# A change to a kernel

A Trainium2 kernel in raw Bass. Each change is traced through the code before it is run; then its result is given, and at the end why.

## The inputs

From the reference program:

~~~python
D_MODEL = 1024
BATCH = 1
SEQ = 1024
DEPTH = 1
DEC_BATCH = 8
DEC_SEQ = 16
PAST_LEN = 1024
CHUNK = 64
Q_BLOCK = 2 * CHUNK
N_HEADS = 16
HEAD_DIM = D_MODEL // N_HEADS
ATT_W = N_HEADS * HEAD_DIM
D_RNN = D_MODEL
RNN_BLOCKS = 16
RNN_BW = D_RNN // RNN_BLOCKS
CONV_W = 4
RG_C = 8.0
D_FF = ((8 * D_MODEL // 3 + 255) // 256) * 256
N_BRANCH = 2
N_MOD = 9
MACARON_W = 0.5
EPS = 1e-6
FGT_BIAS_INIT = 3.0
IN_COLS = 2 * D_RNN + 3 * ATT_W + N_HEADS + N_BRANCH * D_MODEL
IN_SPLITS = (D_RNN, 2 * D_RNN, 2 * D_RNN + ATT_W, 2 * D_RNN + 2 * ATT_W, 2 * D_RNN + 3 * ATT_W, 2 * D_RNN + 3 * ATT_W + N_HEADS, 2 * D_RNN + 3 * ATT_W + N_HEADS + D_MODEL)
kernel_name = 'hybrid_rglru_fox_macaron_stream_step'
~~~

The reference program's inputs, by name, type and shape:

~~~text
x_prompt: float32 [1, 1024, 1024]
x_sample: float32 [8, 16, 1024]
cache_k: float32 [1, 8, 1024, 16, 64]
cache_v: float32 [1, 8, 1024, 16, 64]
cache_logf: float32 [1, 8, 1024, 16]
state_conv: float32 [1, 8, 3, 1024]
state_rglru: float32 [1, 8, 1024]
c_prompt: float32 [1, 1024]
c_sample: float32 [8, 1024]
w_ada: float32 [1, 1024, 9216]
b_ada: float32 [1, 9216]
ffn1_norm: float32 [1, 1024]
ffn1_w1: float32 [1, 1024, 2816]
ffn1_w3: float32 [1, 1024, 2816]
ffn1_w2: float32 [1, 2816, 1024]
mix_norm: float32 [1, 1024]
w_in: float32 [1, 1024, 7184]
b_fgt: float32 [1, 16]
conv_w: float32 [1, 4, 1024]
conv_b: float32 [1, 1024]
rg_wa: float32 [1, 16, 64, 64]
rg_ba: float32 [1, 1024]
rg_wx: float32 [1, 16, 64, 64]
rg_bx: float32 [1, 1024]
rg_lam: float32 [1, 1024]
w_br_rnn: float32 [1, 1024, 1024]
w_br_att: float32 [1, 1024, 1024]
w_out: float32 [1, 1024, 1024]
ffn2_norm: float32 [1, 1024]
ffn2_w1: float32 [1, 1024, 2816]
ffn2_w3: float32 [1, 1024, 2816]
ffn2_w2: float32 [1, 2816, 1024]
final_norm: float32 [1024]
w_ada_f: float32 [1024, 2048]
b_ada_f: float32 [2048]
~~~

## The kernel

This version passes the check below. Parts that the changes do not touch are left out, as marked.

~~~python
import numpy as np
from contextlib import ExitStack
import concourse.bass as bass
from concourse import mybir
F32 = mybir.dt.float32
F32R = mybir.dt.float32r
ALU = mybir.AluOpType
ACT = mybir.ActivationFunctionType
AX = mybir.AxisListType
D = 1024
TP, SB, ST = 1024, 8, 16
TS = SB * ST
T = TP + TS
PAST = 1024
H, HD = 16, 64
KT = D // 128
CH = 384
# ... lines 18 to 21 left out
NMOD = 11
NSEQ = 1 + SB
# ... lines 24 to 26 left out
CREDIT = 4
ds = bass.ds
def tokens_of(chunk):
    return slice(chunk * CH, (chunk + 1) * CH)
def build(nc, a, o):
    with ExitStack() as ctx:
        program(nc, ctx, a, o)
def program(nc, ctx, a, o):
    def sb(stack, name, shape, dt=F32):
        return stack.enter_context(nc.sbuf_tensor(name, shape, dt))
    S = {}
    def sem(name):
        if name not in S:
            S[name] = ctx.enter_context(nc.semaphore(name))
# ... lines 41 to 46 stand in the diff
    w_hi = [sb(ctx, f"w_hi{n}", [128, 2048], F32R) for n in range(2)]
    w_lo = [sb(ctx, f"w_lo{n}", [128, 2048], F32R) for n in range(2)]
    mods = sb(ctx, "mods", [128, NMOD, KT, NSEQ])
# ... lines 50 to 56 stand in the diff
    states = sb(ctx, "states", [128, KT, 36])
    sp4 = sb(ctx, "sp4", [128, KT])
    lam_t = [sb(ctx, f"lam_t{n}", [128, KT]) for n in range(4)]
    past_last = sb(ctx, "past_last", [128, 1])
    tiny_col = sb(ctx, "tiny_col", [128, 1])
    wait_mark = sb(ctx, "wait_mark", [1, 2])
    b_fgt_col = sb(ctx, "b_fgt_col", [H, 1])
    wfl_hi = sb(ctx, "wfl_hi", [128, KT, H], F32R)
    wfl_lo = sb(ctx, "wfl_lo", [128, KT, H], F32R)
    new_logf = sb(ctx, "new_logf", [128, ST])
    new_f = sb(ctx, "new_f", [128, ST])
    ident_r = sb(ctx, "ident_r", [128, 128], F32R)
    causal_r = sb(ctx, "causal_r", [128, 128], F32R)
    pick_r = sb(ctx, "pick_r", [ST, 128], F32R)
    G_FFN1, G_MIX, G_FFN2, G_FINAL, G_CONVW, G_CONVB, G_BA, G_BX, G_LAM = (
        88, 96, 104, 112, 120, 152, 160, 168, 176)
    set2 = ExitStack()
    w_hi.append(sb(set2, "w_hi2", [128, 2048], F32R))
    w_lo.append(sb(set2, "w_lo2", [128, 2048], F32R))
    xs = ExitStack()
    x = sb(xs, "x", [128, KT, T])
    setup = ExitStack()
# ... lines 79 to 86 stand in the diff
    past_rows = sb(setup, "past_rows", [128, PAST // 128, SB * H])
    setup.close()
    normf = ExitStack()
    xn = [sb(normf, f"xn{n}", [128, KT, CH]) for n in range(2)]
    inv = sb(normf, "inv", [128, CH])
    normf.close()
    ffnf = ExitStack()
# ... lines 94 to 106 left out
    st = [sb(projf, f"st{n}", [128, T]) for n in range(2)]
# ... lines 108 to 152 left out
    satf.close()
    zf = ExitStack()
    zt = [sb(zf, f"z{n}", [128, T]) for n in range(3)]
    gb_t = [sb(zf, "gb_t0", [128, CH])]
    zpad = sb(zf, "zpad", [128, 4096 - 3 * T - CH])
    x2 = sb(zf, "x_again", [128, KT, T])
# ... lines 159 to 180 stand in the diff
    OUT_RAWS = (BRA_RAWS[0] + 2, BRA_RAWS[1] + 2)
    FFN2_RAWS = (OUT_RAWS[0] + 2, OUT_RAWS[1] + 2)
    def load_block(eng, block, slot, source):
        raw, ago, _, _ = slot
        eng.wait_ge(sem("w_lo_done"), block - ago + 1 + CREDIT)
        eng.dma_start(w_raw[raw][:].rearrange("p (k n) -> p k n", n=source.shape[-1]), source).then_inc(
            sem(f"w_raw_loaded{raw}"), 16)
    def split_hi(eng, block, slot, loads_before):
        raw, _, st, ago = slot
        eng.wait_ge(sem(f"w_raw_loaded{raw}"), 16 * (loads_before + 1))
        eng.wait_ge(sem("w_used"), block - ago + 1 + CREDIT)
        eng.activation(w_hi[st][:], w_raw[raw][:], ACT.Copy).then_inc(sem("w_hi_done"), 1)
    def split_lo(eng, block, slot):
        raw, _, st, _ = slot
        eng.wait_ge(sem("w_hi_done"), block + 1)
        eng.tensor_tensor(w_lo[st][:], w_raw[raw][:], w_hi[st][:].bitcast(F32), ALU.subtract).then_inc(
            sem("w_lo_done"), 1)
    def wait_block(eng, block):
        eng.wait_ge(sem("w_lo_done"), block + 1 + CREDIT)
    def mm3(eng, out, whi, wlo, ahi, alo, first, last, opens=None):
# ... lines 201 to 203 left out
        eng.matmul(out, whi, alo, start=False, stop=False)
        return eng.matmul(out, wlo, ahi, start=False, stop=last)
    def wcols(st, tile):
        h = w_hi[st][:].rearrange("p (k n) -> p k n", n=256)
        l = w_lo[st][:].rearrange("p (k n) -> p k n", n=256)
# ... lines 209 to 214 stand in the diff
        return nc.dram_tensor(name, shape, F32, kind="Internal").ap()
    x_dram = scratch("x_spill", [128, KT * T])
    q_dram, k_dram, a_dram, ga_dram, gb_dram, z1_dram = (
        scratch(name, [D, T]) for name in ("q_t", "k_t", "a_t", "gate_a_t", "gate_b_t", "z1_t"))
    bias_dram = scratch("prompt_bias", [H, TP])
    past_dram = scratch("sample_bias", [SB * H, PAST + ST])
    COL_XR, COL_GR, COL_Q, COL_K, COL_V, COL_FL = (D * n for n in range(6))
    COL_GA, COL_GB = COL_FL + H, COL_FL + H + D
    def minus_sums(eng, out, logf, initial):
        return eng.tensor_tensor_scan(out, ones[0:out.shape[0], 0:1].to_broadcast(list(out.shape)), logf, initial,
# ... lines 225 to 229 left out
    def log1p_vector(eng, tiles, name, e_ready):
# ... lines 231 to 233 left out
        eng.tensor_scalar(u, e, 1.0, None, ALU.add).then_inc(dve, 1)
        eng.wait_ge(dve, 1)
        eng.tensor_scalar(d, u, -1.0, None, ALU.add).then_inc(dve, 1)
# ... lines 237 to 239 left out
        eng.tensor_tensor(d, d, flag, ALU.add).then_inc(dve, 1)
# ... lines 241 to 243 left out
        eng.tensor_tensor(u, u, flag, ALU.add).then_inc(dve, 1)
# ... lines 245 to 249 left out
    def setup_sync(eng):
        for n in range(2):
            rows = (["b_ada", "b_ada_f"], ["ffn1_norm", "mix_norm", "ffn2_norm", "final_norm", "conv_w",
                                           "conv_b", "rg_ba", "rg_bx", "rg_lam"])[n]
            at = 0
            for name in rows:
# ... lines 256 to 258 left out
                     3: lambda v: v.rearrange("l w (r c) -> (l w r) c", c=128)}[len(v.shape)](v)
                eng.dma_start(vec_rows[n][at:at + v.shape[0], :], v).then_inc(sem("vec_loaded"), 16)
                at += v.shape[0]
# ... lines 262 to 273 stand in the diff
            eng.dma_start(state_rows[1 + n][:], conv_src[96 * n:96 * n + 96, :]).then_inc(sem("state_loaded"), 16)
        eng.dma_start(wfl_raw[:], kview(a["w_in"][0])[:, :, COL_FL:COL_FL + H]).then_inc(sem("fl_loaded"), 16)
# ... lines 276 to 290 stand in the diff
        eng.sem_inc(sem("ri_moved"), 2)
        for n in range(2):
            eng.sem_inc(sem(f"tok_stored{n}"), 16)
            eng.sem_inc(sem(f"st_stored{n}"), 16)
            eng.sem_inc(sem(f"a_stored{n}"), 16)
# ... lines 296 to 302 stand in the diff
        eng.wait_ge(sem("const"), CONSTS + 2)
        eng.activation(causal_r[:], mask_f[:], ACT.Copy).then_inc(sem("const_split"), 1)
        eng.wait_ge(sem("const"), CONSTS + 4)
        eng.activation(pick_r[:], mask_f[0:ST, :], ACT.Copy).then_inc(sem("const_split"), 1)
        eng.wait_ge(sem("fl_loaded"), 32)
        eng.activation(wfl_hi[:], wfl_raw[:], ACT.Copy).then_inc(sem("const_split"), 1)
        eng.wait_ge(sem("params_ready"), 1)
        eng.activation(lam_t[0][:], params[:, G_LAM:G_LAM + KT], ACT.Abs).then_inc(sem("lam_act"), 1)
# ... lines 311 to 333 stand in the diff
                          pattern=[[-1, 128]], channel_multiplier=1).then_inc(sem("const"), 1)
        eng.wait_ge(sem("const_split"), 2)
        eng.memset(mask_f[0:ST, :], 0.0).then_inc(sem("const"), 1)
        eng.wait_ge(sem("const"), CONSTS + 3)
# ... lines 338 to 350 stand in the diff
        eng.transpose(ps[6][:, 88:184], vec_rows[1][:], ident[0:96, 0:96]).then_inc(sem("setup_turned"), 1)
        eng.wait_ge(sem("c_act"), 1)
        for k in range(KT):
            last = eng.transpose(ps[4][:, NSEQ * k:NSEQ * k + NSEQ], c_rows[:, 128 * k:128 * k + 128],
                                 ident[0:NSEQ, 0:NSEQ])
        last.then_inc(sem("setup_turned"), 1)
        def turn_x(slot, tile, loads):
            eng.wait_ge(sem(f"x_rows_loaded{slot}"), 16 * loads)
            for half in range(2):
                eng.wait_ge(sem("x_moved"), tile * 2 + half + 1)
                for k in range(4):
# ... lines 362 to 370 stand in the diff
        for n in range(2):
            last = eng.transpose(ps[7][:, 64 + 96 * n:160 + 96 * n], state_rows[1 + n][:], ident[0:96, 0:96])
        last.then_inc(sem("states_turned"), 1)
        eng.wait_ge(sem("past_loaded"), 16 * SB)
        for half in range(2):
            eng.wait_ge(sem("bank7_moved"), half + 1)
# ... lines 377 to 403 stand in the diff
        for name in ("u_free", "y_free"):
# ... lines 405 to 421 stand in the diff
        eng.tensor_copy(conv_state[:], ps[7][:, 64:256]).then_inc(sem("bank7_moved"), 1)
        past_f = past_rows[:].rearrange("p k n -> p (k n)")
        for half in range(2):
            eng.wait_ge(sem("states_turned"), half + 2)
            eng.wait_ge(sem("bank7_moved"), half + 1)
            minus_sums(eng, past_f[:, 512 * half:512 * half + 512], ps[7], past_f[:, 511:512] if half else 0.0).then_inc(sem("bank7_moved"), 1)
        eng.wait_ge(sem("bank7_moved"), 3)
# ... lines 429 to 431 left out
        eng.tensor_tensor(wfl_lo[:], wfl_raw[:], wfl_hi[:].bitcast(F32), ALU.subtract).then_inc(sem("fl_w_lo"), 1)
        log1p_vector(eng, [t[:] for t in lam_t], "lam", 2)
        eng.tensor_scalar(lam_t[1][:], params[:, G_LAM:G_LAM + KT], -1.0, 0.0, ALU.mult, ALU.max).then_inc(sem("lam_dve"), 1)
        eng.wait_ge(sem("lam_dve"), LOG1P_STEPS + 1)
# ... lines 436 to 451 stand in the diff
                                     ALU.add, ALU.mult).then_inc(sem("mod_final"), 1)
        for m, half in ((2, 0.5), (5, 1.0), (8, 0.5)):
            eng.tensor_scalar(mods[:, m], mods[:, m], 1.0, half, ALU.add, ALU.mult).then_inc(sem("mod_final"), 1)
    def seq_bc(mod, k0=0, k1=KT):
        return mods[:, mod, k0:k1, 1:NSEQ].unsqueeze(3).to_broadcast([128, k1 - k0, SB, ST])
# ... lines 457 to 459 left out
            eng.wait_ge(sem("sq_ready"), g + 1)
# ... lines 461 to 465 left out
    def norm_scalar(eng, n, x_ready):
        for c in range(NC):
# ... lines 468 to 472 left out
            eng.activation(xn[c % 2][:], x[:, :, tokens_of(c)], ACT.Square).then_inc(sem("sq_ready"), 1)
# ... lines 474 to 476 left out
    def norm_hi(eng, g, c):
# ... lines 478 to 480 left out
        eng.activation(inv[:], ps[6 + c % 2][:, 0:CH], ACT.Sqrt, scale=1.0 / D, bias=eps_col[:]).then_inc(sem("rms_ready"), 1)
        eng.wait_ge(sem("h_ready"), g + 1)
        eng.activation(acts_hi[:, :, tokens_of(c)], xn[c % 2][:], ACT.Copy).then_inc(sem("h_hi"), 1)
    def norm_vector(eng, n):
        mod = (0, 3, 6)[n]
        if n == 0:
            eng.wait_ge(sem("mod_final"), 7)
        for c in range(NC):
# ... lines 489 to 498 left out
            eng.tensor_tensor(acts_lo[:, :, tokens_of(c)], h[:], acts_hi[:, :, tokens_of(c)].bitcast(F32),
                              ALU.subtract).then_inc(sem("h_lo"), 1)
# ... lines 501 to 521 left out
    def ffn_tensor(eng, f):
        block0 = (B_FFN1, B_FFN2)[f]
        with eng.Fori(0, FF_PAIRS) as i:
            it = f * FF_PAIRS + i
            for c in range(NC):
                for t in range(2):
                    n = 2 * c + t
                    g = it * 6 + n
                    eng.wait_ge(sem("u_free"), g - 2 + 1 + CREDIT)
# ... lines 531 to 534 left out
                    for which, bank in ((0, 2 * (n % 2)), (1, 2 * (n % 2) + 1)):
                        whi, wlo = wcols(FFN_SLOTS[which][2], t)
                        for k in range(KT):
                            opens = sem("w_used") if (n, which, k) == (0, 0, 0) else None
                            last = mm3(eng, ps[bank][:, 0:CH], whi[k], wlo[k], acts_hi[:, k, tokens_of(c)],
                                       acts_lo[:, k, tokens_of(c)], k == 0, k == KT - 1, opens)
                        if (n, which) == (5, 0):
                            last.then_inc(sem("w_used"), 1)
# ... lines 543 to 546 left out
            for c in range(NC):
                eng.wait_ge(sem("u_lo_done"), it * 6 + 2 * c + 2)
                for d in range(KT):
                    eng.wait_ge(sem("y_free"), it * 24 + c * 8 + d - 4 + 1 + CREDIT)
                    for t in range(2):
                        opens = sem("w_used") if (c, d, t) == (0, 0, 0) else None
# ... lines 553 to 556 left out
    def ffn_scalar(eng, f):
        block0, raws = ((B_FFN1, FFN1_RAWS), (B_FFN2, FFN2_RAWS))[f]
        eng.wait_ge(sem("h_lo"), NC * (0, 2)[f] + NC)
        with eng.Fori(0, FF_PAIRS) as i:
# ... lines 561 to 564 left out
            for n in range(6):
# ... lines 566 to 568 left out
                eng.wait_ge(sem("u_free"), g - 2 + 1 + CREDIT)
                eng.activation(gated[n % 2][:], ps[2 * (n % 2)][:, 0:CH], ACT.Silu).then_inc(sem("gated_ready"), 1)
                eng.wait_ge(sem("u_free"), g + 1 + CREDIT)
                eng.activation(u_hi[:, t, tokens_of(c)], u_f[n % 2][:], ACT.Copy).then_inc(sem("u_hi_done"), 1)
    def ffn_gpsimd(eng, f):
        block0 = (B_FFN1, B_FFN2)[f]
        with eng.Fori(0, FF_PAIRS) as i:
# ... lines 576 to 578 left out
            for n in range(6):
                c, t = n // 2, n % 2
                eng.wait_ge(sem("u_hi_done"), it * 6 + n + 1)
                eng.tensor_tensor(u_lo[:, t, tokens_of(c)], u_f[n % 2][:], u_hi[:, t, tokens_of(c)].bitcast(F32),
                                  ALU.subtract).then_inc(sem("u_lo_done"), 1)
# ... lines 584 to 606 left out
        last = eng.scalar_tensor_tensor(xt[:, d, t0:t0 + cp], bank[:, 0:cp], mods[:, gate, d, 0:1],
                                        xt[:, d, t0:t0 + cp], ALU.mult, ALU.add)
# ... lines 609 to 616 left out
            eng.wait_ge(sem("sq_ready"), g + 1)
# ... lines 618 to 638 left out
            eng.activation(xf[:], x[:, :, tokens_of(c)], ACT.Square).then_inc(sem("sq_ready"), 1)
# ... lines 640 to 743 left out
                                   sem("w_used") if (n, k) == (0, 0) else None)
# ... lines 745 to 768 left out
    def proj_scalar(eng):
# ... lines 770 to 781 left out
        def body(i, first):
            for j in range(7):
                for n in range(6):
# ... lines 785 to 790 left out
                    bank = ps[n][:, 0:CH]
# ... lines 792 to 804 left out
                    else:
# ... lines 806 to 810 left out
                        if c == NC - 1 and j != V:
                            eng.wait_ge(sem("proj_free"), g + 1 + 6)
                            dst = {Q: q_dram, K: k_dram, GA: ga_dram, GB: gb_dram}[j]
                            eng.dma_start(dst[ds(tile * 128, 128), :], st[t][:]).then_inc(sem(f"st_stored{t}"), 16)
# ... lines 815 to 823 left out
                    if (j, n) == (GA, 0):
                        for u in range(2):
                            eng.wait_ge(sem("rnn_done"), i * 2 + u + 1 + 2)
                            eng.dma_start(a_dram[ds(i * 256 + u * 128, 128), :], gl[u][:]).then_inc(sem(f"a_stored{u}"), 16)
# ... lines 828 to 830 left out
    def move_tokens(eng, i, j, n):
# ... lines 832 to 834 left out
        slot = n % 2
        eng.wait_ge(sem("tok_turned"), e + 1)
        eng.wait_ge(sem(f"tok_stored{slot}"), ((i * 2 + which) * 4 + TOK_BEFORE[n] + 1) * 16)
        eng.activation(tok[slot][:], ps[6 + slot][:, 0:CH].rearrange("p (m d) -> p m d", m=3), ACT.Copy).then_inc(sem("tok_moved"), 1)
# ... lines 839 to 843 left out
        eng.dma_start(prompt[:, 3 * c:3 * c + m1, cols], tok[slot][:, 0:m1, :]).then_inc(sem(f"tok_stored{slot}"), 16)
        if c == NC - 1:
            sample = o[name + "_sample"][0].rearrange("s t h d -> (s t) (h d)")
            eng.dma_start(sample[:, cols], tok[slot][:, 2, :]).then_inc(sem(f"tok_stored{slot}"), 16)
# ... lines 848 to 861 left out
    def forget_out(eng):
        eng.wait_ge(sem("bias_ready"), 1)
        eng.dma_start(bias_dram, rt[0][0:H, 0:TP]).then_inc(sem("bias_stored"), 16)
        eng.wait_ge(sem("lft_ready"), 1)
        eng.dma_start(o["logf_prompt"][0, 0].rearrange("(m p) h -> p m h", p=128), lft[:, 0:TP // 128, :]).then_inc(sem("logf_stored"), 16)
        eng.dma_start(o["logf_sample"][0].rearrange("s t h -> (s t) h"), lft[:, TP // 128, :]).then_inc(sem("logf_stored"), 16)
# ... lines 868 to 872 left out
    class Steps:
        def __init__(self, eng, name, base):
            self.eng, self.sem, self.base, self.n = eng, sem(name), base, 0
# ... lines 876 to 878 left out
        def settle(self):
            self.eng.wait_ge(self.sem, self.base + self.n)
    RNN_STEPS = 2 * 21
    def proj_vector(eng):
        eng.sem_inc(sem("rnn_done"), 2)
# ... lines 884 to 889 left out
        eng.tensor_tensor(it[1][0:H, :], it[1][0:H, :], rt[0][0:H, :], ALU.subtract).then_inc(sem("fl_done"), 1)
        eng.wait_ge(sem("fl_done"), 1)
        minus_sums(eng, rt[0][0:H, 0:TP], it[1][0:H, 0:TP], 0.0).then_inc(sem("bias_ready"), 1)
        def body(i, first):
# ... lines 894 to 920 left out
            for t in range(2):
# ... lines 922 to 944 left out
                eng.tensor_copy(states[:, ds(tile, 1), 28:36], xc[t][:, TP + ST - 1:T:ST].unsqueeze(1)).then_inc(sem("states_ready"), 1)
# ... lines 946 to 949 left out
        with eng.Fori(1, N_IT) as i:
            body(i, False)
    G_BRR = 42 * N_IT
    def brr_sync(eng):
# ... lines 954 to 956 left out
        w = kview(a["w_br_rnn"][0])
        def gate_in(j, t):
            if j == 0:
# ... lines 960 to 966 stand in the diff
        load_block(eng, B_BRR, BRR_SLOTS[0], w[:, :, 0:256])
        gate_in(0, 0)
        gate_in(0, 1)
        load_block(eng, B_BRR + 1, BRR_SLOTS[1], w[:, :, 256:512])
        for j in range(4):
            if j < 2:
                load_block(eng, B_BRR + j + 2, BRR_SLOTS[j + 2], w[:, :, 256 * j + 512:256 * j + 768])
# ... lines 974 to 981 left out
        eng.dma_start(past_dram[:, PAST:PAST + ST], new_f[:]).then_inc(sem("past_stored"), 16)
# ... lines 983 to 987 left out
    def brr_tensor(eng):
        for j in range(4):
            for n in range(6):
# ... lines 991 to 1001 left out
                for k in range(KT):
                    last = mm3(eng, ps[n][:, 0:CH], whi[k], wlo[k], acts_hi[:, k, tokens_of(c)],
                               acts_lo[:, k, tokens_of(c)], k == 0, k == KT - 1,
                               sem("w_used") if (n, k) == (0, 0) else None)
# ... lines 1006 to 1013 left out
            if j == 2:
                eng.wait_ge(sem("lf16_loaded"), 16)
                eng.wait_ge(sem("state_out_ready"), 2)
                eng.transpose(ps[6][:, 0:ST], lf16[:], ident[0:ST, 0:ST]).then_inc(sem("lf16_turned"), 1)
    def brr_scalar(eng):
        eng.wait_ge(sem("a_loaded"), 16)
        eng.wait_ge(sem("proj_full"), G_BRR)
        for c in range(NC):
            eng.activation(acts_hi[:, :, tokens_of(c)], a_stage[:, :, tokens_of(c)], ACT.Copy).then_inc(sem("a_hi"), 1)
# ... lines 1023 to 1026 left out
        for half in range(2):
            eng.activation(state_out[:, 512 * half:512 * half + 512], ps[6 + half][0:36, :], ACT.Copy).then_inc(sem("state_out_ready"), 1)
    def brr_gpsimd(eng):
        for j in range(1, 4):
            split_lo(eng, B_BRR + j, BRR_SLOTS[j])
    def brr_vector(eng):
        for c in range(NC):
            eng.wait_ge(sem("a_hi"), c + 1)
            eng.tensor_tensor(acts_lo[:, :, tokens_of(c)], a_stage[:, :, tokens_of(c)],
                              acts_hi[:, :, tokens_of(c)].bitcast(F32), ALU.subtract).then_inc(sem("a_lo"), 1)
        for j in range(4):
            for n in range(6):
# ... lines 1039 to 1045 stand in the diff
                eng.tensor_copy(new_logf[:], ps[6][:, 0:ST]).then_inc(sem("lf16_moved"), 1)
                eng.wait_ge(sem("lf16_moved"), 1)
                minus_sums(eng, new_f[:], new_logf[:], past_last[:]).then_inc(sem("new_f_ready"), 1)
    PAIRS = H // 2
    STEPS = 16
    def att_sync(eng):
# ... lines 1052 to 1055 left out
        eng.wait_ge(sem("past_stored"), 32)
        v_rows = o["v_prompt"][0, 0].rearrange("(m p) h d -> p m (h d)", p=128)
        with eng.Fori(0, PAIRS) as i:
            for hh in range(2):
                hd = i * 2 + hh
                eng.wait_ge(sem("pa_split"), hd + 1)
                for half in range(2):
                    rows = slice(64 * half, 64 * half + 64)
                    eng.dma_start(kf[rows, :], k_dram[ds(i * 128 + hh * 64, 64), 0:TP]).then_inc(sem("kq_loaded"), 16)
                    eng.dma_start(qf[rows, :], q_dram[ds(i * 128 + hh * 64, 64), 0:TP]).then_inc(sem("kq_loaded"), 16)
                eng.wait_ge(sem("pa_max"), i * 16 + 8 * hh + 8)
                eng.dma_start(kbias[hh][:], bias_dram[ds(hd, 1), :].to_broadcast([128, TP])).then_inc(sem(f"kbias_loaded{hh}"), 16)
                eng.wait_ge(sem("pa_pv"), i * 16 + 8 * hh + 8)
                eng.dma_start(vh[hh][:], v_rows[:, :, ds(hd * 64, 64)]).then_inc(sem(f"vh_loaded{hh}"), 16)
    def att_tensor(eng):
        eng.sem_inc(sem("pa_s"), 16)
        eng.sem_inc(sem("pa_pv"), 16)
# ... lines 1073 to 1138 left out
    def att_scalar(eng):
        eng.sem_inc(sem("pa_c4"), 1)
# ... lines 1141 to 1162 left out
    def att_gpsimd(eng):
        eng.sem_inc(sem("pa_split"), 1)
        def body(i, hh):
            hd = i * 2 + hh
            eng.wait_ge(sem("pa_hi"), hd + 1)
            eng.tensor_tensor(k_lo[hh][:], kf[:], k_hi[hh][:].bitcast(F32), ALU.subtract).then_inc(sem("pa_k_lo"), 1)
            eng.wait_ge(sem("pa_k_lo"), hd + 1)
            low = slice(64, 128)
            eng.tensor_tensor(q_hl[hh][low, :], qf[low, :], q_hl[hh][low, :].bitcast(F32), ALU.subtract).then_inc(sem("pa_split"), 1)
# ... lines 1172 to 1174 left out
    def att_vector(eng):
        eng.sem_inc(sem("pa_max"), 16)
        eng.sem_inc(sem("pa_c5"), 1)
        eng.sem_inc(sem("pa_out"), 2)
        eng.sem_inc(sem("pa_turned_in"), 1)
        with eng.Fori(0, PAIRS) as i:
            def maxima(k):
# ... lines 1182 to 1188 left out
                eng.tensor_tensor_reduce(pr[k % 4][:, 0:keys], psum[:, 1024 * (k % 2):1024 * (k % 2) + keys],
                                         kbias[hh][:, 0:keys], 1.0, -3e38, ALU.add, ALU.max, st_[:, 0:1]).then_inc(sem("pa_max"), 1)
# ... lines 1191 to 1215 left out
            for bk in range(2):
                cols = slice(512 * bk, 512 * bk + 512)
                hi = acts_hi[:, ds(i, 1), cols].rearrange("p o t -> p (o t)")
                lo = acts_lo[:, ds(i, 1), cols].rearrange("p o t -> p (o t)")
# ... lines 1220 to 1255 left out
    def sat_tensor(eng):
# ... lines 1257 to 1259 left out
        def scores(b, g):
            u = b * 2 + g
            base = 1536 * g
# ... lines 1263 to 1286 left out
        def finish(b, g):
            u = b * 2 + g
            base = 1536 * g
# ... lines 1290 to 1313 left out
    def sat_scalar(eng):
        eng.sem_inc(sem("sa_kev6"), 1)
        def stage(vb, vg, ub, ug):
# ... lines 1317 to 1327 left out
            if ub is not None:
                u = ub * 2 + ug
                base = 1536 * ug
# ... lines 1331 to 1334 left out
                eng.activation(spT[0:ST, NEWK, :], psum[0:ST, base + 1024:base + 1152], ACT.Copy).then_inc(sem("sa_pe2"), 1)
# ... lines 1336 to 1341 left out
    def sat_vector(eng):
        eng.sem_inc(sem("sa_kev7"), 1)
        eng.sem_inc(sem("sa_out"), 2)
# ... lines 1345 to 1347 left out
        def stage(vb, vg, ub, ug):
            for p in range(4):
# ... lines 1350 to 1358 left out
                if p == 0:
                    eng.wait_ge(sem("sa_sc"), u * 4 + 4 + 5)
                    eng.memset(wait_mark[:, 1:2], 0.0)
                    eng.tensor_tensor_reduce(sp[ug][:], psum[:, 1536 * ug:1536 * ug + PAST + ST], sp[ug][:], 1.0, -3e38,
                                             ALU.add, ALU.max, s_[:, 0:1]).then_inc(sem("sa_max"), 1)
# ... lines 1364 to 1370 left out
            if ub is not None:
                u = ub * 2 + ug
                base = 1536 * ug
                eng.wait_ge(sem("sa_pt1"), u + 1)
                eng.wait_ge(sem("sa_pv"), u + 2)
                eng.tensor_copy(spT[:, 4:8, :], psum[:, base + 512:base + 1024].rearrange("p (k n) -> p k n", k=4)).then_inc(sem("sa_pe1"), 1)
# ... lines 1377 to 1398 left out
    def merge_loads_ahead(eng):
        for j in range(2):
            load_block(eng, B_BRA + j, PAIR_SLOTS[j], pair_block("w_br_att")(j))
    def merge_sync(eng):
        eng.wait_ge(sem("sa_out"), UNITS + 2)
        def gate(q):
# ... lines 1405 to 1411 stand in the diff
            eng.dma_start(zt[d][:], z1_dram[128 * d:128 * d + 128, :]).then_inc(sem("z1_loaded"), 16)
        load_block(eng, B_BRA + 2, PAIR_SLOTS[0], pair_block("w_br_att")(2))
        eng.dma_start(x[:].rearrange("p k t -> p (k t)"), x_dram).then_inc(sem("x_again"), 16)
        for q in range(2, 24):
            gate(q)
            if q == 6:
                load_block(eng, B_BRA + 3, PAIR_SLOTS[1], pair_block("w_br_att")(3))
            if q in (12, 18):
                j = q // 6 - 2
                load_block(eng, B_OUT + j, PAIR_SLOTS[j], pair_block("w_out")(j))
        for j in (2, 3):
            load_block(eng, B_OUT + j, PAIR_SLOTS[j % 2], pair_block("w_out")(j))
    def merge_tensor(eng):
        for block0, base, done in ((B_BRA, 0, "m_free"), (B_OUT, 24, "o_free")):
            for j in range(4):
                for n in range(6):
# ... lines 1428 to 1440 left out
                    for k in range(KT):
                        last = mm3(eng, ps[n][:, 0:CH], whi[k], wlo[k], acts_hi[:, k, tokens_of(c)],
                                   acts_lo[:, k, tokens_of(c)], k == 0, k == KT - 1,
                                   sem("w_used") if (n, k) == (0, 0) else None)
# ... lines 1445 to 1448 left out
    def merge_scalar(eng):
# ... lines 1450 to 1454 left out
        for c in range(NC):
            for d in range(KT):
                eng.activation(acts_hi[:, d, tokens_of(c)], zt[d][:, tokens_of(c)], ACT.Copy).then_inc(sem("z_hi"), 1)
        for j in range(1, 4):
            pair_split(eng, B_OUT, j)
    def merge_gpsimd(eng):
        for j in range(1, 4):
            split_lo(eng, B_BRA + j, PAIR_SLOTS[j % 2])
        for j in range(4):
            split_lo(eng, B_OUT + j, PAIR_SLOTS[j % 2])
    def merge_vector(eng):
        for q in range(24):
# ... lines 1467 to 1473 stand in the diff
            eng.wait_ge(sem("m_step"), q + 1)
            z_ = zt[tile][:, tokens_of(c)]
            eng.tensor_tensor(z_, z_, gb_t[q % 2][:], ALU.add).then_inc(sem("m_free"), 1)
        for c in range(NC):
            for d in range(KT):
                eng.wait_ge(sem("z_hi"), 8 * c + d + 1)
                eng.tensor_tensor(acts_lo[:, d, tokens_of(c)], zt[d][:, tokens_of(c)],
                                  acts_hi[:, d, tokens_of(c)].bitcast(F32), ALU.subtract).then_inc(sem("z_lo"), 1)
        eng.wait_ge(sem("x_again"), 16)
        for q in range(24):
            d, c, n = q // 3, q % 3, q % 6
            eng.wait_ge(sem("m_full"), 24 + q + 1)
            add_gated(eng, ps[n], x, d, c, 5, "o_free", FF_PAIRS * KT + d)
    def x_set_up(eng):
        eng.wait_ge(sem("x_moved"), 2 * (T // 128) + CREDIT)
        eng.wait_ge(sem("mod_final"), 7)
    def x_after_ffn1(eng):
        eng.wait_ge(sem("y_free"), FF_PAIRS * 24 + CREDIT)
    def x_after_mixer(eng):
        eng.wait_ge(sem("o_free"), 24)
    block = ctx.enter_context(nc.Block())
    @block.sync
# ... lines 1496 to 1581 left out
~~~

## The check

Each version is built for the chip and then run in the instruction-level simulator with its race detector on. The run must end, and the outputs must be finite and agree with the reference within bounds. A version can fail by a data race, a semaphore race, a deadlock, NaN or inf, wrong values, a read of memory that it has not written, or a refusal by the build. The simulator fills memory that was never written with NaN and refuses most reads of bytes that still belong to an earlier tile.

## Change 1, to the kernel above

~~~diff
--- before.py
+++ after.py
@@ -41,6 +41,9 @@
         return S[name]
     psum = ctx.enter_context(nc.psum_tensor("psum", [128, 8 * 512], F32))
     ps = [psum[:, 512 * n:512 * n + 512] for n in range(8)]
+    adaf = ExitStack()
+    ada_w = [sb(adaf, f"ada_w{n}", [128, KT, 512]) for n in range(4)]
+    adaf.close()
     acts_hi = sb(ctx, "acts_hi", [128, KT, T], F32R)
     acts_lo = sb(ctx, "acts_lo", [128, KT, T], F32R)
     w_raw = [sb(ctx, f"w_raw{n}", [128, 2048]) for n in range(2)]
@@ -50,7 +53,6 @@
     params = sb(ctx, "params", [128, 88 + 96])
     ident = sb(ctx, "ident", [128, 128])
     ones = sb(ctx, "ones", [128, 128])
-    sum_rows = sb(ctx, "sum_rows", [2 * NSEQ, NSEQ])
     eps_col = sb(ctx, "eps_col", [128, 1])
     conv_state = sb(ctx, "conv_state", [128, SB * 3 * KT])
     h0 = sb(ctx, "h0", [128, SB * KT])
@@ -79,8 +81,8 @@
     x_rows = [sb(setup, f"x_rows{n}", [128, D]) for n in range(2)]
     vec_rows = [sb(setup, "vec_rows0", [88, 128]), sb(setup, "vec_rows1", [96, 128])]
     c_rows = sb(setup, "c_rows", [NSEQ, D])
-    cT = sb(setup, "cT", [128, KT, 2 * NSEQ], F32R)
-    mod_rows = [sb(setup, f"mod_rows{n}", [2 * NSEQ, 256]) for n in range(2)]
+    cT = sb(setup, "cT", [128, KT, NSEQ])
+    mod_rows = [sb(setup, f"mod_rows{n}", [NSEQ, 512]) for n in range(2)]
     state_rows = [sb(setup, "h0_rows", [SB * KT, 128])] + [sb(setup, f"conv_rows{n}", [96, 128]) for n in range(2)]
     wfl_raw = sb(setup, "wfl_raw", [128, KT, H])
     mask_f = sb(setup, "mask_f", [128, 128])
@@ -159,22 +161,20 @@
     zt += [sb(zf, f"z{n}", [128, T]) for n in range(3, KT)]
     gb_t.append(sb(zf, "gb_t1", [128, CH]))
     zf.close()
+    CONSTS = 4
     NORMS_BEFORE = 3
-    N_ADA = 4 * NMOD
-    B_FFN1 = N_ADA
+    B_FFN1 = 0
     B_PROJ = B_FFN1 + 3 * FF_PAIRS
     N_PROJ = 28
     B_BRR = B_PROJ + N_PROJ
     B_BRA = B_BRR + 4
     B_OUT = B_BRA + 4
     B_FFN2 = B_OUT + 4
-    ADA_SLOTS = [(0, 2, 0, 2), (1, 2, 1, 2)]
     FFN_SLOTS = [(0, 1, 2, 3), (1, 2, 0, 3), (0, 2, 1, 3)]
     PROJ_SLOTS = [(0, 1, 2, 3), (1, 2, 0, 2), (0, 2, 1, 3), (1, 2, 2, 3), (0, 2, 0, 3), (1, 2, 1, 3), (0, 2, 0, 2)]
     BRR_SLOTS = [(0, 1, 2, 3), (1, 2, 1, 3), (0, 2, 0, 3), (1, 2, 1, 2)]
     PAIR_SLOTS = [(0, 2, 0, 2), (1, 2, 1, 2)]
-    ADA_RAWS = (0, 0)
-    FFN1_RAWS = (N_ADA // 2, N_ADA // 2)
+    FFN1_RAWS = (0, 0)
     PROJ_RAWS = (FFN1_RAWS[0] + 2 * FF_PAIRS, FFN1_RAWS[1] + FF_PAIRS)
     BRR_RAWS = (PROJ_RAWS[0] + 16, PROJ_RAWS[1] + 12)
     BRA_RAWS = (BRR_RAWS[0] + 2, BRR_RAWS[1] + 2)
@@ -209,6 +209,7 @@
         return [h[:, k, 128 * tile:128 * tile + 128] for k in range(KT)], [l[:, k, 128 * tile:128 * tile + 128] for k in range(KT)]
     def kview(w):
         return w.rearrange("(k p) n -> p k n", p=128)
+    ADA_HALVES = 2 * NMOD
     w_ada_v = kview(a["w_ada"][0])
     w_adaf_v = kview(a["w_ada_f"])
     def scratch(name, shape):
@@ -262,12 +263,18 @@
         eng.dma_start(c_rows[0:1, :], a["c_prompt"]).then_inc(sem("c_loaded"), 16)
         eng.dma_start(c_rows[1:NSEQ, :], a["c_sample"]).then_inc(sem("c_loaded"), 16)
         xp = a["x_prompt"][0].rearrange("(m p) d -> m p d", p=128)
-        with eng.Fori(0, TP // 256) as i:
-            for k in range(2):
-                eng.wait_ge(sem("x_turned"), i * 4 + 2 * k - 2 + CREDIT)
-                eng.dma_start(x_rows[k][:], xp[i * 2 + k]).then_inc(sem(f"x_rows_loaded{k}"), 16)
-        eng.wait_ge(sem("x_turned"), 14 + CREDIT)
-        eng.dma_start(x_rows[0][:], a["x_sample"].rearrange("s t d -> (s t) d")).then_inc(sem("x_rows_loaded0"), 16)
+        def load_ada(h, slot, source):
+            eng.wait_ge(sem("ada_full"), h + 1)
+            eng.dma_start(ada_w[slot][:], source).then_inc(sem(f"ada_loaded{slot}"), 16)
+        def load_x(slot, tile, source):
+            eng.wait_ge(sem("x_turned"), tile * 2 - 2 + CREDIT)
+            eng.dma_start(x_rows[slot][:], source).then_inc(sem(f"x_rows_loaded{slot}"), 16)
+        with eng.Fori(0, 4) as i:
+            for k in range(4):
+                load_ada(i * 4 + k, k, w_ada_v[:, :, ds((i * 4 + k) * 512, 512)])
+                if k % 2 == 1:
+                    load_x(k // 2, i * 2 + k // 2, xp[i * 2 + k // 2])
+        load_x(0, TP // 128, a["x_sample"].rearrange("s t d -> (s t) d"))
         eng.dma_start(state_rows[0][:], a["state_rglru"].rearrange("l s (r c) -> (l s r) c", c=128)).then_inc(sem("state_loaded"), 16)
         conv_src = a["state_conv"].rearrange("l s j (r c) -> (l s j r) c", c=128)
         for n in range(2):
@@ -276,15 +283,11 @@
         eng.dma_start(b_fgt_col[:], a["b_fgt"].rearrange("l h -> h l")).then_inc(sem("fl_loaded"), 16)
         for b in range(SB):
             eng.dma_start(past_rows[:, :, H * b:H * b + H], a["cache_logf"][0, b].rearrange("(k p) h -> p k h", p=128)).then_inc(sem("past_loaded"), 16)
+        for h in range(16, ADA_HALVES):
+            view, at = (w_ada_v, h) if h < 18 else (w_adaf_v, h - 18)
+            load_ada(h, h % 4, view[:, :, 512 * at:512 * at + 512])
         eng.wait_ge(sem("bank7_moved"), 3)
         eng.dma_start(past_dram[:, 0:PAST], past_rows[:].rearrange("p k n -> p (k n)")).then_inc(sem("past_stored"), 16)
-        def ada(mod0, n, view):
-            with eng.Fori(0, n) as i:
-                for q in range(4):
-                    load_block(eng, (i + mod0) * 4 + q, ADA_SLOTS[q % 2],
-                               view[:, :, ds(i * D + q * 256, 256)])
-        ada(0, 9, w_ada_v)
-        ada(9, 2, w_adaf_v)
     def setup_scalar(eng):
         eng.sem_inc(sem("proj_free"), 6)
         eng.sem_inc(sem("tok_moved"), 2)
@@ -296,7 +299,7 @@
         eng.wait_ge(sem("c_loaded"), 32)
         eng.activation(c_rows[:], c_rows[:], ACT.Silu).then_inc(sem("c_act"), 1)
         eng.wait_ge(sem("setup_turned"), 2)
-        eng.activation(cT[:, :, 0:NSEQ], ps[4][:, 0:KT * NSEQ].rearrange("p (k s) -> p k s", k=KT),
+        eng.activation(cT[:], ps[4][:, 0:KT * NSEQ].rearrange("p (k s) -> p k s", k=KT),
                        ACT.Copy).then_inc(sem("c_act"), 1)
         eng.wait_ge(sem("const"), CONSTS)
         eng.activation(ident_r[:], ident[:], ACT.Copy).then_inc(sem("const_split"), 1)
@@ -311,23 +314,14 @@
         eng.wait_ge(sem("lam_act"), 1)
         eng.activation(lam_t[0][:], lam_t[0][:], ACT.Exp, scale=-1.0).then_inc(sem("lam_act"), 1)
         log1p_scalar(eng, lam_t[1][:], "lam")
-        with eng.Fori(0, NMOD) as i:
-            for q in range(4):
-                split_hi(eng, i * 4 + q, ADA_SLOTS[q % 2], i * 2 + q // 2)
     def setup_gpsimd(eng):
         eng.sem_inc(sem("w_lo_done"), CREDIT)
         eng.memset(ident[:], 0.0).then_inc(sem("const"), 1)
         eng.memset(ones[:], 1.0).then_inc(sem("const"), 1)
-        eng.memset(sum_rows[:], 0.0).then_inc(sem("const"), 1)
         eng.memset(eps_col[:], EPS).then_inc(sem("const"), 1)
-        eng.wait_ge(sem("const"), 4)
+        eng.wait_ge(sem("const"), 3)
         eng.affine_select(out=ident[:], in_=ident[:], compare_op=ALU.not_equal, fill=1.0, base=0,
                           pattern=[[-1, 128]], channel_multiplier=1).then_inc(sem("const"), 1)
-        eng.affine_select(out=sum_rows[:], in_=sum_rows[:], compare_op=ALU.not_equal, fill=1.0, base=0,
-                          pattern=[[-1, NSEQ]], channel_multiplier=1).then_inc(sem("const"), 1)
-        eng.wait_ge(sem("const"), 6)
-        eng.affine_select(out=sum_rows[:], in_=sum_rows[:], compare_op=ALU.not_equal, fill=1.0, base=-NSEQ,
-                          pattern=[[-1, NSEQ]], channel_multiplier=1).then_inc(sem("const"), 1)
         eng.memset(mask_f[:], 0.0).then_inc(sem("const"), 1)
         eng.wait_ge(sem("const"), CONSTS + 1)
         eng.affine_select(out=mask_f[:], in_=mask_f[:], compare_op=ALU.is_ge, fill=MASKED, base=0,
@@ -338,13 +332,10 @@
         eng.affine_select(out=mask_f[0:ST, :].rearrange("p (h q) -> p h q", q=ST),
                           in_=mask_f[0:ST, :].rearrange("p (h q) -> p h q", q=ST), compare_op=ALU.not_equal,
                           fill=1.0, base=0, pattern=[[0, 8], [-1, ST]], channel_multiplier=1).then_inc(sem("const"), 1)
-        with eng.Fori(0, NMOD) as i:
-            for q in range(4):
-                split_lo(eng, i * 4 + q, ADA_SLOTS[q % 2])
-    CONSTS = 7
     def setup_tensor(eng):
         eng.sem_inc(sem("w_used"), CREDIT - 1)
         eng.sem_inc(sem("x_turned"), CREDIT)
+        eng.sem_inc(sem("ada_full"), CREDIT)
         eng.wait_ge(sem("const"), CONSTS)
         eng.wait_ge(sem("vec_loaded"), 16 * 11)
         eng.transpose(ps[6][:, 0:88], vec_rows[0][:], ident[0:88, 0:88])
@@ -362,9 +353,28 @@
                     last = eng.transpose(ps[2 * slot + half][:, 128 * k:128 * k + 128],
                                          x_rows[slot][:, 512 * half + 128 * k:512 * half + 128 * k + 128], ident[:])
                 last.then_inc(sem("x_turned"), 1)
-        with eng.Fori(0, TP // 256) as i:
-            for k in range(2):
-                turn_x(k, i * 2 + k, i + 1)
+        def ada(h, slot, loads):
+            eng.wait_ge(sem(f"ada_loaded{slot}"), 16 * loads)
+            for k in range(KT):
+                last = eng.matmul(ps[4 + slot % 2][0:NSEQ, :], cT[:, k, :], ada_w[slot][:, k, :],
+                                  start=(k == 0), stop=(k == KT - 1))
+            last.then_inc(sem("ada_full"), 1)
+        def turn_rows(h, slot):
+            eng.wait_ge(sem("mod_rows_ready"), h + 1)
+            eng.wait_ge(sem("mod_ready"), h + 1)
+            for t in range(4):
+                last = eng.transpose(ps[6][:, NSEQ * t:NSEQ * t + NSEQ], mod_rows[slot % 2][:, 128 * t:128 * t + 128],
+                                     ident[0:NSEQ, 0:NSEQ])
+            last.then_inc(sem("mod_turned"), 1)
+        eng.wait_ge(sem("c_act"), 2)
+        ada(0, 0, 1)
+        with eng.Fori(0, 4) as i:
+            for k in range(4):
+                h = i * 4 + k
+                ada(h + 1, (k + 1) % 4, i + 1 + (k + 1) // 4)
+                turn_rows(h, k)
+                if k % 2 == 1:
+                    turn_x(k // 2, i * 2 + k // 2, i + 1)
         turn_x(0, TP // 128, TP // 256 + 1)
         eng.wait_ge(sem("state_loaded"), 48)
         eng.transpose(ps[7][:, 0:64], state_rows[0][:], ident[0:64, 0:64])
@@ -377,27 +387,10 @@
             for k in range(4):
                 last = eng.transpose(ps[7][:, 128 * k:128 * k + 128], past_rows[:, 4 * half + k, :], ident[:])
             last.then_inc(sem("states_turned"), 1)
-        eng.wait_ge(sem("cT_lo"), 1)
-        with eng.Fori(0, NMOD) as i:
-            for q in range(4):
-                bank, st = 4 + q % 2, q % 2
-                wait_block(eng, i * 4 + q)
-                hi = w_hi[st][:].rearrange("p (k n) -> p k n", n=256)
-                lo = w_lo[st][:].rearrange("p (k n) -> p k n", n=256)
-                for k in range(KT):
-                    mm = eng.matmul(ps[bank][0:2 * NSEQ, 0:256], cT[:, k, :], hi[:, k, :], start=(k == 0), stop=False)
-                    if k == 0:
-                        mm.then_inc(sem("w_used"), 1)
-                    last = eng.matmul(ps[bank][0:2 * NSEQ, 0:256], cT[:, k, :], lo[:, k, :], start=False, stop=(k == KT - 1))
-                last.then_inc(sem("ada_full"), 1)
-                eng.wait_ge(sem("mod_rows_ready"), i * 4 + q + 1)
-                if q == 0:
-                    eng.wait_ge(sem("mod_ready"), i + 1)
-                for t in range(2):
-                    col = (2 * q + t) * NSEQ
-                    last = eng.matmul(ps[6][:, col:col + NSEQ], mod_rows[q % 2][:, 128 * t:128 * t + 128],
-                                      sum_rows[:], start=True, stop=True)
-                last.then_inc(sem("mod_turned"), 1)
+        for h in range(16, ADA_HALVES):
+            if h + 1 < ADA_HALVES:
+                ada(h + 1, (h + 1) % 4, (h + 1) // 4 + 1)
+            turn_rows(h, h % 4)
     def setup_vector(eng):
         eng.sem_inc(sem("x_moved"), CREDIT)
         eng.sem_inc(sem("mod_ready"), 1)
@@ -405,17 +398,28 @@
             eng.sem_inc(sem(name), CREDIT)
         eng.wait_ge(sem("setup_turned"), 1)
         eng.tensor_copy(params[:], ps[6][:, 0:184]).then_inc(sem("params_ready"), 1)
-        eng.wait_ge(sem("c_act"), 2)
-        eng.tensor_tensor(cT[:, :, NSEQ:2 * NSEQ], ps[4][:, 0:KT * NSEQ].rearrange("p (k s) -> p k s", k=KT),
-                          cT[:, :, 0:NSEQ].bitcast(F32), ALU.subtract).then_inc(sem("cT_lo"), 1)
         def move_x(slot, tile):
             for half in range(2):
                 eng.wait_ge(sem("x_turned"), tile * 2 + half + 1 + CREDIT)
                 eng.tensor_copy(x[:, 4 * half:4 * half + 4, ds(tile * 128, 128)],
                                 ps[2 * slot + half][:].rearrange("p (k n) -> p k n", k=4)).then_inc(sem("x_moved"), 1)
-        with eng.Fori(0, TP // 256) as i:
-            for k in range(2):
-                move_x(k, i * 2 + k)
+        def copy_rows(h, slot):
+            eng.wait_ge(sem("ada_full"), h + 1 + CREDIT)
+            eng.tensor_copy(mod_rows[slot % 2][:], ps[4 + slot % 2][0:NSEQ, :]).then_inc(sem("mod_rows_ready"), 1)
+        def add_bias(h, mod, half):
+            eng.wait_ge(sem("mod_turned"), h + 1)
+            eng.tensor_tensor(mods[:, mod, 4 * half:4 * half + 4, :],
+                              ps[6][:, 0:4 * NSEQ].rearrange("p (k s) -> p k s", k=4),
+                              params[:, ds(h * 4, 4)].unsqueeze(2).to_broadcast([128, 4, NSEQ]),
+                              ALU.add).then_inc(sem("mod_ready"), 1)
+        eng.wait_ge(sem("params_ready"), 1)
+        copy_rows(0, 0)
+        with eng.Fori(0, 4) as i:
+            for k in range(4):
+                copy_rows(i * 4 + k + 1, (k + 1) % 4)
+                add_bias(i * 4 + k, i * 2 + k // 2, k % 2)
+                if k % 2 == 1:
+                    move_x(k // 2, i * 2 + k // 2)
         move_x(0, TP // 128)
         eng.wait_ge(sem("states_turned"), 1)
         eng.tensor_copy(h0[:], ps[7][:, 0:64])
@@ -436,16 +440,11 @@
         eng.tensor_tensor(lam_t[0][:], lam_t[0][:], lam_t[1][:], ALU.add).then_inc(sem("lam_dve"), 1)
         eng.wait_ge(sem("lam_dve"), LOG1P_STEPS + 2)
         eng.tensor_scalar(sp4[:], lam_t[0][:], 4.0, None, ALU.mult).then_inc(sem("lam_dve"), 1)
-        eng.wait_ge(sem("params_ready"), 1)
-        with eng.Fori(0, NMOD) as i:
-            for q in range(4):
-                eng.wait_ge(sem("ada_full"), i * 4 + q + 1)
-                eng.tensor_copy(mod_rows[q % 2][:], ps[4 + q % 2][0:2 * NSEQ, 0:256]).then_inc(sem("mod_rows_ready"), 1)
-            eng.wait_ge(sem("mod_turned"), i * 4 + 4)
-            eng.tensor_tensor(mods[:, i, :, :], ps[6][:, 0:KT * NSEQ].rearrange("p (k s) -> p k s", k=KT),
-                              params[:, ds(i * KT, KT)].unsqueeze(2).to_broadcast([128, KT, NSEQ]),
-                              ALU.add).then_inc(sem("mod_ready"), 1)
-        eng.wait_ge(sem("mod_ready"), NMOD + 1)
+        for h in range(16, ADA_HALVES):
+            if h + 1 < ADA_HALVES:
+                copy_rows(h + 1, (h + 1) % 4)
+            add_bias(h, h // 2, h % 2)
+        eng.wait_ge(sem("mod_ready"), ADA_HALVES + 1)
         for m, g in ((1, G_FFN1), (4, G_MIX), (7, G_FFN2), (10, G_FINAL)):
             eng.scalar_tensor_tensor(mods[:, m], mods[:, m], 1.0,
                                      params[:, g:g + KT].unsqueeze(2).to_broadcast([128, KT, NSEQ]),
@@ -960,7 +959,7 @@
                 eng.wait_ge(sem(f"st_stored{t}"), (4 * N_IT + 1) * 16)
             else:
                 eng.wait_ge(sem(f"z1_stored{t}"), 16 * j)
-            eng.dma_start(st[t][:], ga_dram[256 * j + 128 * t:256 * j + 128 * t + 128, :]).then_inc(sem(f"ga_loaded{t}"), 16)
+            eng.dma_start(st[t][:], ga_dram[256 * j + 128 * t:256 * j + 128 * t + 128, :]).then_inc(sem(f"gate_loaded{t}"), 16)
         def out(j, t):
             eng.wait_ge(sem("br_free"), 6 * j + 3 * t + 3)
             eng.dma_start(z1_dram[256 * j + 128 * t:256 * j + 128 * t + 128, :], st[t][:]).then_inc(sem(f"z1_stored{t}"), 16)
@@ -1039,7 +1038,7 @@
                 t, c = n // 3, n % 3
                 eng.wait_ge(sem("br_full"), 6 * j + n + 1)
                 if c == 0:
-                    eng.wait_ge(sem(f"ga_loaded{t}"), 16 * (j + 1))
+                    eng.wait_ge(sem(f"gate_loaded{t}"), 16 * (j + 1))
                 eng.tensor_tensor(st[t][:, tokens_of(c)], ps[n][:, 0:CH], st[t][:, tokens_of(c)], ALU.mult).then_inc(sem("br_free"), 1)
             if j == 3:
                 eng.wait_ge(sem("lf16_turned"), 1)
@@ -1405,7 +1404,7 @@
             tile, c = q // 3, q % 3
             if q >= 2:
                 eng.wait_ge(sem("m_free"), q - 1)
-            eng.dma_start(gb_t[q % 2][:], gb_dram[128 * tile:128 * tile + 128, tokens_of(c)]).then_inc(sem(f"gb_loaded{q % 2}"), 16)
+            eng.dma_start(gb_t[q % 2][:], gb_dram[128 * tile:128 * tile + 128, tokens_of(c)]).then_inc(sem(f"gate_loaded{q % 2}"), 16)
         gate(0)
         gate(1)
         for d in range(KT):
@@ -1467,7 +1466,7 @@
             j, n = q // 6, q % 6
             tile, c = q // 3, q % 3
             eng.wait_ge(sem("m_full"), q + 1)
-            eng.wait_ge(sem(f"gb_loaded{q % 2}"), 16 * (q // 2 + 1))
+            eng.wait_ge(sem(f"gate_loaded{q % 2}"), 16 * (q // 2 + 1 + 4))
             if q == 0:
                 eng.wait_ge(sem("z1_loaded"), 16 * KT)
             eng.tensor_tensor(gb_t[q % 2][:], ps[n][:, 0:CH], gb_t[q % 2][:], ALU.mult).then_inc(sem("m_step"), 1)
~~~

### Trace

1. The diff, in its order.
- `ada_w` x4 [128,8,512] F32 in stack `adaf`, closed before `acts_hi`/`acts_lo`.
- `sum_rows` goes. `cT` becomes F32 [128,8,9], and `mod_rows` becomes [9,512] x2.
- `CONSTS = 4` moves up. `B_FFN1 = 0`, `FFN1_RAWS = (0,0)`, and the ADA slots go.
- `ADA_HALVES = 22` is new.
- `setup_sync`: `load_ada`, `load_x`, a four-trip loop, halves 16 to 21, then the past store. Semaphores: `ada_full`, `ada_loaded0..3`.
- `setup_scalar`: full `cT` copy, no splits.
- `setup_gpsimd`: three memsets, one select, no splits.
- `setup_tensor`: `ada`, `turn_rows`, `turn_x` interleaved over banks 0-6.
- `setup_vector`: `copy_rows`, `add_bias`, `move_x` interleaved.
- `ga_loaded`/`gb_loaded` merge into `gate_loaded`.

2. Space. Each `ada_w` is 8*512*4 = 16384 B, four are 65536 B. `acts_hi` plus `acts_lo` is 2*8*1152*4 = 73728 B, so the overlay fits inside them. The setup stack is 8192+1024+4096+288+4096+1536+512+512+4096 = 24352 B, below `normf` at 2*12288+1536 = 26112 B. The peak does not rise. The `zpad` arithmetic starts at `set2` and does not use `sum_rows`: 3*1152+384+256 = 4096 still holds.

3. Could `acts_hi` be written while `ada_w` is in use? `norm_hi` writes it after `wait_ge(sem("h_ready"), g + 1)`. The Vector side first waits `mod_final >= 7`. Those increments follow `wait_ge(sem("mod_ready"), ADA_HALVES + 1)`, 23 = 1 + 22 `add_bias`. Each of those follows its transposes, its row copy and its matmuls. All weight DMAs were consumed by those matmuls. Ordered.

4. Load slots. `load_ada(h)` waits `ada_full >= h+1` with credit 4, so h-3 halves are finished.
- h=0..3: met by credit.
- h=4: needs 5, half 0 done, slot 0 free.
- h=16: needs 17, halves 0..12 done, slot 0's last reader 12 included.
- h=21: needs 22, halves 0..17 done.

Load counts: `ada(h + 1, (k + 1) % 4, i + 1 + (k + 1) // 4)` gives half 1 one load, half 4 two, half 16 five. The tail gives `(h+1)//4+1`, half 17 five and half 21 six. One DMA per `ada_loaded` semaphore is in flight, because the next waits for the reader. The weights match too: 18 halves from `w_ada`, 4 from `w_ada_f`.

5. PSUM banks 4 and 5. Half 0 overwrites the `c_rows` transposes in bank 4. It waits `c_act >= 2`, whose second increment is the Scalar copy that reads them. The old Vector reader is gone with `cT_lo`. `ada(h+1)` reuses the bank of h-1 after `turn_rows(h-1)` waited `mod_rows_ready >= h`, the copy of h-1. Middle trip h=9: `ada(10)` into bank 4 follows the copy of 8. Closed, and no engine reads the bank being written.

6. Bank 6. The initial `mod_ready` credit does not follow the `params` copy, so can `turn_rows(0)` overwrite the parameters? It also waits `mod_rows_ready >= 1`, given by `copy_rows(0, 0)` after `wait_ge(sem("params_ready"), 1)`. Later, `turn_rows(h)` waits `mod_ready >= h+1`, that is h biases added. Closed.

7. `mod_rows` reuse: `copy_rows(h+1)` follows `add_bias(h-1)`, which waited `mod_turned >= h`, so the transposes that read the same parity are complete. Indices: h=4i+k gives mod 2i+k//2 and half k%2. Bias columns are 4h..4h+3, at h=21 84..87, the last of 88. Shapes [128,4,9] agree on all operands.

8. Matmul legality. `cT[:, k, :]` is [128,9] fp32 and `ada_w[slot][:, k, :]` is [128,512] fp32. The output [9,512] is 2048 B per partition, one bank, which is the limit stated by the Trainium skill's PSUM page. `start` is set at k=0 only, and no second accumulating group is open in that bank. Transposes [9,128] against `ident[0:9,0:9]` fit [128,9].

9. Deadlock? Sync at i, k=1 loads tile 2i after tile 2i-2 is turned, which Tensor does at trip i-1, k=1. At k=3 it waits for tile 2i-1, turned after `ada(4i)`, whose load is already issued. At the end Tensor needs load 16 before `turn_x` of tile 7. Sync needs `x_turned >= 18` for tile 8, i.e. 14 halves, tiles 0..6. Tile 6 is turned at i=3, k=1, before `ada(16)`. Vector's order mirrors Tensor's, with `copy_rows(h+1)` before `add_bias(h)`. The tail loads precede the `bank7_moved` wait, and none of them needs the past store. No cycle.

10. Constants: memsets bring `const` to 3 and the select to 4. The `mask_f` memset gives 5 = `CONSTS + 1`, its select 6, and the later waits shift alike. Could the memset's increment stand for the select's in `wait_ge(sem("const"), CONSTS)`? The Trainium skill's PSUM page gives GpSimdE a strict FIFO. But its GPSIMD page warns that cores may start the next instruction early. Completion needs all eight cores, each doing its shares in order, so the select completes no later. Closed.

11. Renumbered blocks. FFN block 0: load needs `w_lo_done >= 4`, the credit. Its split needs `w_used >= 2`, and 3 is given. Block 1 needs 3. Block 2 needs raw 0 free (`w_lo_done >= 5`) and `w_used >= 4`, the opening of block 0. Raw counts start at (0,0), as nothing loaded them earlier. Later bases derive from these.

12. `gate_loaded`. The four `ga` loads per slot bring 64. Merge waits `16 * (q // 2 + 1 + 4)`, 80 at q=0 and 256 at q=23. The first `gb` load waits `sa_out`, long after Vector consumed j=3. Gate q+2 waits `m_free >= q+1`, the consumption of q. Two loads never mix. Whether another left-out line uses the old names is not visible. The printed semaphore count grows by four, less `cT_lo` and two gates, net one. The total cannot be formed.

13. The past store now follows all ada loads, and its source `past_rows` (offset 20256 to 24352) lies under `xn[1]` (12288 to 24576). What holds the Scalar write of `xn[1]` back until the store has read? `x_set_up` waits only `x_moved` and `mod_final`. The only printed wait on `past_stored` is in `att_sync`. Formerly the offset was 18496 to 22592, also under `xn[1]`, and neither `x_set_up` nor the ada chain waited on it there. The Trainium skill's DMA page says later DMAs do not prove an earlier one finished, so only a `past_stored` wait orders it. Such a wait would sit in left-out norm or block lines. If it is there, it stays valid, since the count to 16 is unchanged, and Sync can reach the store without the norm. This stays a residual risk.

14. Weighing. The traced rings, banks, counts and overlays agree. The riskiest new access is `acts_hi` over `ada_w`, closed by `wait_ge(sem("mod_ready"), ADA_HALVES + 1)`. The one place not closed by print is the past store against `xn[1]`, a possible data race that depends on unseen lines. The forecast is a pass.

Verdict before the run: it passes the check (chance of passing: 74 in 100).

### Result

The version failed with a data race.

~~~text
RaceCondition: Single-core race (core 0)
WRITE(xn1) without proper synchronization with prior op READ(past_rows) that updates past_stored to 16, but this WRITE only waited on past_stored >= 0. The prior op is SDMA packets on HWDGE queue of SP (qSPDynamicHW) engines 0,1,2,3,4,5,6,7,8,9,10,11,12,13,14,15 (#57 on engine 0).
Prior Instruction I-158 :  SP DMACopy wait:S[bank7_moved]>=3 out=[dt.float32@sample_bias_set:[[1040, 128], [1, 1024]]] in=[dt.float32@past_rows_set:[[1024, 128], [1, 1024]]] queue=qSPDynamicHW mode=Copy oob_is_err=True cce_op=AluOpType.bypass single_packet=False ant_dge_precooked=True  update:S[past_stored]+=16
Current Instruction I-813 : ACT Activation out=[dt.float32@xn1_set:[[3072, 128], [1, 3072]]] in=[dt.float32@x_set+384:[[9216, 128], [1152, 8], [1, 384]], 0, 1, 0] func=ActivationFunctionType.Square  update:S[sq_ready]++1
~~~

## Trying a fix

Step 13 found this. I-158 is its store reading `past_rows`, moved by the change behind every `load_ada`. I-813 is the Square of `norm_scalar` writing `xn1`, input `x_set+384`, chunk 1; it waited `past_stored >= 0`. Scalar needs 16 before that write, the first over those bytes.

~~~diff
--- before.py
+++ after.py
@@ -470,4 +470,6 @@
             if c >= 2:
                 eng.wait_ge(sem("h_lo"), g - 1)
+            if (n, c) == (0, 1):
+                eng.wait_ge(sem("past_stored"), 16)
             eng.activation(xn[c % 2][:], x[:, :, tokens_of(c)], ACT.Square).then_inc(sem("sq_ready"), 1)
             if c >= 1:
~~~

The wait takes all 16 increments of the past store before the first write of `xn[1]`. The store needs only `bank7_moved >= 3` and earlier Sync work, none of it the norm, so no cycle arises. The increment to 32 comes from `brr_sync`, likely well after this wait. `xn[0]` and `inv` miss the bytes of `past_rows`. No space is added. What remains is a second fault that this one hid, in the new loops or in `gate_loaded`. Chance of passing: 84 in 100.

The patched version passed the check.

The run confirms the cure in the simulator (not run on a chip). The wait for 16 takes the store's full count before the `xn[1]` write of chunk 1, and adds no wait elsewhere. No second fault appeared. That `norm_scalar` is called with `n` 0 first rests on left-out lines, as does the "likely" for the increment to 32. Nothing of the change is given up.

## Why change 1 failed

Within one ring, a later packet's write comes after an earlier packet's read. Before the change every ada `load_block` followed the store on SP's queue over the same 16 engines. Their completions led through `w_raw_loaded`, the splits, `ada_full` and `mod_ready` to `mod_final`, and so proved the read of `past_rows` done. The ada loads that `mod_final` proves landed now all precede the store, and say nothing of a DMA issued after them. The patch goes by the rule of the Trainium skill's DMA page: it waits for the full count of the store's own semaphore.

A chip has no order here either. A late store could write normalisation squares into `sample_bias`. The store is queued directly behind load 21, so an actual loss is likely rare (not run).

The trace in hindsight. Step 13 found the exact pair and both offsets, then left it as a residual risk. It said of the old code that "neither `x_set_up` nor the ada chain waited on it there" and that "only a `past_stored` wait orders it". The first is true only in that nothing there waited on `past_stored` itself. The removed loop `ada(0, 9, w_ada_v)` stood after the store, so its 16-engine completions carried the order. The second is too strict even for the new code: a wait for a load issued after the store, over every engine that the store uses, would also prove its read done. It is true only that no load that `mod_final` proves landed follows the store.

The rule it was drawn from, that later DMAs do not prove an earlier one finished, was stretched too far. On SP's queue it holds for a later DMA on fewer engines than the earlier one. It does not hold for a later write after an earlier read in the same ring. The removed lines of the diff, read with that order, would have shown that the move took the protection away.

The printed `x_set_up` has no such wait, yet step 14 forecast a pass by supposing one in unseen lines. The patched version supplies it directly before the write. These recounted figures hold: 24352 B, the `ada_full` thresholds, 80 to 256 for `gate_loaded`, and a net of one semaphore.

To carry over. When a change moves a DMA behind others on its queue, check whether the waited completion of a later DMA, over every engine that the moved one uses, had proved its read finished before its SBUF source is reused.
